# A change to a kernel

A Trainium2 kernel in raw Bass. Each change is traced through the code before it is run; then its result is given, and at the end why.

## The inputs

From the reference program:

~~~python
D_MODEL = 1024
BATCH = 1
SEQ = 256
DEPTH = 2
N_MIXERS = 2
ROPE_THETA = 500000.0
ROT_DIM = 16
Q_BLOCK = 128
NORM_EPS = 1e-6
NEG_INF = -1e30
DA_HEAD_DIM = 64
DA_V_DIM = 2 * DA_HEAD_DIM
DA_HEADS = D_MODEL // DA_V_DIM
NSA_HEAD_DIM = 64
NSA_HEADS = D_MODEL // NSA_HEAD_DIM
NSA_KV_GROUPS = 2
NSA_HEADS_PER_GROUP = NSA_HEADS // NSA_KV_GROUPS
NSA_CMP_BLOCK = 32
NSA_CMP_STRIDE = 16
NSA_CMP_HIDDEN = 4 * NSA_HEAD_DIM
NSA_SEL_BLOCK = 64
NSA_TOP_N = 16
NSA_WINDOW = 512
NSA_FORCE = 1e4
NSA_IN_DIM = NSA_HEADS * NSA_HEAD_DIM + 6 * NSA_KV_GROUPS * NSA_HEAD_DIM + 3 * NSA_HEADS
MOE_GROUPS = 4
MOE_EXPERTS_PER_GROUP = 8
MOE_EXPERTS = MOE_GROUPS * MOE_EXPERTS_PER_GROUP
MOE_TOP_K = 2
MOE_HIDDEN = D_MODEL // 4
N_MEM = 256
MLSTM_HEADS = 4
MLSTM_HEAD_DIM = D_MODEL // 16
MLSTM_WIDTH = MLSTM_HEADS * MLSTM_HEAD_DIM
MLSTM_CHUNK = 64
MLSTM_CONV = 4
CONF_CHANNELS = D_MODEL // 4
CONF_KERNEL = 31
FOX_HEADS = 8
FOX_HEAD_DIM = D_MODEL // 16
FOX_BLOCK = 128
def setup_inputs(seed=0):
    out = dict(first_inputs(seed))
    for name, value in second_inputs(seed + 1).items():
        if name != "x":
            out[name + "_2"] = value
    return out
def setup_inputs(seed=0):
    import zlib
    import numpy as np
    out = dict(_drawn_inputs(seed))
    spreads = {}
    factors = {'nsa_cmp_pos': 4.171,
     'nsa_cmp_b1': 8.0,
     'moe_b_group': 4.867,
     'moe_b_expert': 2.715,
     'mlstm_conv_b_2': 3.1,
     'mlstm_b_i_2': 64.0,
     'conf_ln_w_2': 3.873,
     'conf_ln_b_2': 2.941,
     'norm_xattn_w_2': 4.175,
     'norm_mem_w_2': 3.564,
     'norm_final_w_2': 8.416,
     'norm_ffn_w_2': 3.726}
    for name, (base, spread) in spreads.items():
        noise = np.random.default_rng([zlib.crc32(name.encode()), seed]).standard_normal(out[name].shape)
        drawn = base * np.exp(spread * noise) if base else spread * noise
        out[name] = __import__('jax').numpy.asarray(drawn.astype(out[name].dtype))
    for name, factor in factors.items():
        out[name] = (out[name] * factor).astype(out[name].dtype)
    return out
~~~

## The kernel

This version passes the check below. Parts that the changes do not touch are left out, as marked.

~~~python
import math
from contextlib import ExitStack
import numpy as np
import concourse.bass as bass
from concourse import mybir
P = 128
D = 1024
T = 256
KC = D // P
NTILE = 256
HID = 256
NEG = -1e30
# ... lines 13 to 20 left out
LEAD = 10
FIXED = 3
TMAX = 18
NENT = 4 * (TMAX + 1)
M2 = FF2 // HID
TAIL = 6
# ... lines 27 to 32 stand in the diff
          "a1": [(4, j - 2, j + 1) for j in range(8)] + [(5, j + 8, j + 1) for j in range(8)]}
ADA_ROUTE = {"normed": (0, 3), "tokens": (3, 5), "counts": (5, 7), "gathered": (7, 8)}
F32 = mybir.dt.float32
I32 = mybir.dt.int32
ALU = mybir.AluOpType
ACT = mybir.ActivationFunctionType
AX = mybir.AxisListType
ROW_TILES = [
    [("ada_b", 96), ("c", 8), ("cmp_b1", 4), ("subln", 1)],
    [("norm_g", 32), ("final_g", 8), ("norm_mix", 16), ("norm_x", 16), ("norm_mem", 16),
     ("norm_ffn", 16), ("norm_final", 8)],
# ... lines 44 to 48 left out
for _t, _rows in enumerate(ROW_TILES):
# ... lines 50 to 53 left out
CONSTS = [("ident", P), ("mean_d", P), ("invfreq", 1), ("eps", 1), ("halfpi", 1), ("mean_128", P), ("mean_64", P),
# ... lines 55 to 147 left out
def build(nc, t):
    ctx = ExitStack()
    with ctx:
# ... lines 151 to 153 left out
        def S(name):
            if name not in sems:
                sems[name] = ctx.enter_context(nc.semaphore(name))
            return sems[name]
# ... lines 158 to 161 left out
        X = sb("X", [P, KC, T])
        H = sb("H", [P, KC, T])
        MEM = sb("MEM", [P, KC, T])
        BIG = sb("BIG", [P, 4 * KC, T])
        Q = BIG[:, 0:KC, :]
        K = BIG[:, KC:2 * KC, :]
        V = BIG[:, 2 * KC:3 * KC, :].rearrange("p (s c) t -> p s (c t)", s=2)
# ... lines 169 to 174 stand in the diff
        PICK4 = flat[:, 3072:3328].rearrange("p (s i n) -> p s i n", s=2, i=4)
        PICKW4 = flat[:, 3328:3584].rearrange("p (s i n) -> p s i n", s=2, i=4)
        PUT4 = flat[:, 3584:3840]
        YTK4 = flat[:, 3840:4864]
        SIL4 = flat[:, 4864:5120]
# ... lines 180 to 184 left out
        COUNT, SIZE, EXIST, BS, TOT, CUM, RANK, N3, HALVES, MM, M2X, C1, C2 = (
            few(i, n) for i, n in enumerate((1, 4, 4, 8, 8, 8, 8, 1, 16, 1, 1, 1, 1)))
# ... lines 187 to 198 left out
        SQ = sb("SQ", [P, KC, T])
# ... lines 200 to 208 left out
        RS = sb("RS", [P, 2, T])
# ... lines 210 to 243 left out
        PSB = [ctx.enter_context(nc.psum_tensor(f"B{i}", [P, 512], F32)) for i in range(8)]
# ... lines 245 to 251 left out
        def con(name, n=None, rows=P):
            a = CAT[name]
            return CON[0:rows, a:a + (n or dict(CONSTS)[name])]
        def col(name, i=0):
            return COLS[:, COL[name] + i:COL[name] + i + 1]
        ident = con("ident")
        def two(ap):
            return ap.rearrange("p (s t) -> p s t", s=2)
# ... lines 260 to 263 left out
        def pair(**kw):
            j = dict(kind="std", scale=0.125, mask=causal, keys=[128, 256], rows=[128, 128], turns=(0, 1),
# ... lines 266 to 296 left out
        def x_pairs():
            return [pair(q=[Q[:, h, :] for h in hs], k=[K[:, h, :] for h in hs], mask=nomask, keys=[256, 256], dv=128,
                         scale=128 ** -0.5, parts=(0, 0), outs=list(hs),
# ... lines 300 to 332 left out
        def cols8(name, l=0):
            return COLS[:, COL[name] + l * KC:COL[name] + l * KC + KC]
# ... lines 335 to 344 left out
        def nth(tag):
            return ORDER.index(tag) + 1
        def filled(tag):
            return KC * (FILLED.index(tag) + 1)
# ... lines 349 to 388 left out
        def _(sp):
            for i in range(4):
                n = sum(k for _, k in ROW_TILES[i])
                sp.dma_start(SQ[0:n, i, 0:P], t[f"rows{i}"]).then_inc(S("rows_in"), 16)
            sp.dma_start(CON[:, 0:NFIRST], t["consts"][:, 0:NFIRST]).then_inc(S("con_in"), 16)
            sp.dma_start(BIG[:, 16:24, :].rearrange("p (s c) t -> p s (c t)", s=2),
                         t["x"].rearrange("(s p) d -> p s d", p=P)).then_inc(S("x_in"), 16)
            def wait_free(holder):
# ... lines 397 to 399 left out
                if kind == "static":
                    sp.wait_ge(S("a_used"), n + 1)
            def load_unit(name, i, src):
# ... lines 403 to 406 left out
                sp.dma_start(W[:, slot, 0:width], src).then_inc(S(f"a_in{slot}"), 16)
# ... lines 408 to 411 left out
            def load_item(tag, w, u, src):
                n = UNITS[tag]
                if u >= NWIDE:
                    sp.wait_ge(S(f"f_used_{tag}"), w * n + (u - NWIDE + 1))
# ... lines 416 to 421 left out
                else:
                    last = max(k for k in range(n) if k % NWIDE == u)
                    sp.wait_ge(S(f"f_used_{tag}"), (w - 1) * n + (last + 1))
                sp.dma_start(unit(u), src).then_inc(landed(0, u)[0], 16)
            def wait_lent(tag, u):
                if tag == "m2" and u == "mem":
                    sp.wait_ge(S("a_used"), AT["x_k1", NTILES["x_k1"] - 1] + 1)
                elif tag == "m2" and u == "pre":
                    sp.wait_ge(S("scores"), BEFORE["fx1"][0] + len(ATTENDED["fx1"]))
                elif u in ("low", "high"):
                    a = {"m0": "a0", "m1": "a1", "m2": "xt1"}[tag]
                    sp.wait_ge(S("mixed"), BEFORE[a][0] + len(ATTENDED[a]))
                elif u == "sq":
                    sp.wait_ge(S("normed"), filled(tag))
                elif u == "h":
                    sp.wait_ge(S("htok_mm"), 4 * NTH[tag] + 4)
            def load_part(tag, w, part, sources):
                first = isinstance(w, int) and 3 * w + part < NCYC
                if not isinstance(w, int):
                    sp.wait_ge(S(f"f_used_{tag}"), w * 9 + (3 * part - 6))
                elif not first:
                    sp.wait_ge(S(f"f_used_{tag}"), 9 * w + 3 * part - 3 * NCYC + 3)
                units = units3(tag, w, part)
                for j, src in sources.items():
# ... lines 446 to 451 left out
                    sp.dma_start(units[j], src).then_inc(landed3(tag, w, part)[0], 16)
            def load_triple(tag, w, src):
                at = w * 3
                firsts = {j: sp.value_load(FIRST[0:1, at + j:at + j + 1] if isinstance(w, int) else FIRST[0:1, bass.ds(at + j, 1)],
# ... lines 456 to 458 left out
            def load_triples(tag, src):
# ... lines 460 to 462 left out
                sp.wait_ge(S("plan"), NTH[tag] + 1)
                for w in range(FIXED, LEAD):
                    load_triple(tag, w, src)
                triples = sp.value_load(ITEMS[0:1, 0:1], min_val=LEAD + 1, max_val=TMAX)
                with sp.Fori(LEAD, triples) as w:
                    load_triple(tag, w, src)
                if tag == "m1":
                    sp.dma_start(OTOK, t["mem"].rearrange("(s p) d -> p s d", p=P)).then_inc(S("x_in"), 16)
                sp.wait_ge(S(f"f_used_{tag}"), triples * 9)
            def load_wide(tag, src):
                order = wide_order(M2)
                for u, (c, part) in enumerate(order):
                    load_item(tag, 0, u, src[3 * c + part])
                sp.wait_ge(S("plan"), NTH[tag] + 1)
                final = sp.value_load(ITEMS[0:1, 1:2], min_val=1 + TAIL, max_val=W2 - 1)
                with sp.Fori(0, final) as before:
                    first = sp.value_load(FIRST[0:1, bass.ds(before + 1, 1)], min_val=0, max_val=3 * M2 * (E2 - 1))
                    for u, (c, part) in enumerate(order):
                        load_item(tag, before + 1, u, src[bass.ds(first + (3 * c + part), 1)].rearrange("a p n -> p (a n)"))
            def load_rest():
                sp.dma_start(CON[:, NFIRST:], t["consts"][:, NFIRST:]).then_inc(S("rest_in"), 16)
                sp.dma_start(SMW[:, :], t["small"]).then_inc(S("rest_in"), 16)
                sp.dma_start(RB[:, :, :].rearrange("p a b -> p (a b)"),
                             t["route_b"].to_broadcast([P, 108])).then_inc(S("rest_in"), 16)
                sp.dma_start(PB[:, :], t["pre_b"]).then_inc(S("rest_in"), 16)
                sp.dma_start(W2D[:, :, :, :].rearrange("p a b c -> p (a b c)"), t["cmp_w2"]).then_inc(S("rest_in"), 16)
            for run in RUNS:
# ... lines 490 to 493 left out
                else:
                    for name in run:
                        if name == "d0":
                            for c, part in chunk_order(M2):
                                load_unit("d0", (c, part), t["wf2"][3 * c + part])
                        elif name.startswith("ada"):
                            for k in range(KC):
                                load_unit(name, k, t["ada"][KC * int(name[3:]) + k])
                        else:
# ... lines 503 to 510 stand in the diff
        @block.tensor
        def _(pe):
            def mm(out, lhsT, rhs, start, stop, **kw):
                return nc.tensor.matmul(out, lhsT, rhs, start=start, stop=stop, **kw)
            pe.wait_ge(S("con_in"), 16)
            pe.wait_ge(S("rows_in"), 64)
            for i in range(4):
                n = sum(k for _, k in ROW_TILES[i])
                last = nc.tensor.transpose(PSB[3][:, i * P:i * P + n], SQ[0:n, i, 0:P], ident[0:n, 0:n])
            last.then_inc(S("cols_mm"), 1)
            def turn_in(r):
                src = V if r < 4 else OTOK
                for c in range(2):
                    for s in range(2):
                        cc = 2 * (r % 4) + c
                        last = nc.tensor.transpose(PSB[4 + r % 4][:, c * T + s * P:c * T + s * P + P],
                                                   src[:, s, cc * P:cc * P + P], ident)
# ... lines 528 to 539 left out
            def ada_turn(i):
# ... lines 541 to 543 left out
                for b in range(4):
                    last = nc.tensor.transpose(ADA_COLS[i][:, P * b:P * b + P], ADA_ROWS[i][:, P * b:P * b + P], ident)
# ... lines 546 to 558 left out
            def tile(name, i, src, tokens=False, nk=KC, fresh=None, halfway=None):
# ... lines 560 to 564 left out
                for s in range(2):
                    for k in range(nk):
                        if fresh == "heads" and s == 0:
                            pe.wait_ge(S("group_done"), k + 1)
                        elif fresh and s == 0:
                            pe.wait_ge(S("normed"), filled(fresh) - KC + k + 1)
# ... lines 571 to 586 left out
            def mean_along(tag, i):
                pe.wait_ge(S("squares"), 4 * (nth(tag) - 1) + i + 1)
                for k in ((0, 1) if i == 2 else (6, 7)):
                    last = mm(PSB[3][:, 0:T], con("mean_d"), SQ[:, k, :], k == 0, k == 7)
                if i == 3:
                    last.then_inc(S("mean_sq"), 1)
            def mean_of(tag, i):
                pe.wait_ge(S("squares"), 4 * (nth(tag) - 1) + i + 1)
                for k in (2 * i, 2 * i + 1):
                    last = mm(PSB[3][:, 0:T], con("mean_d"), SQ[:, k, :], k == 0, k == KC - 1)
                if i == 3:
                    last.then_inc(S("mean_sq"), 1)
            def norm(tag):
                for i in range(4):
                    mean_of(tag, i)
# ... lines 602 to 691 left out
            def head_mean(h):
                pe.wait_ge(S("group_sq"), h + 1)
                mm(HEADSQ[h % 2], con("mean_128"), SQ[:, 2 + h % 4, :], True, True).then_inc(S("group_mean"), 1)
# ... lines 695 to 701 left out
            def route(tag, small):
                pe.wait_ge(S("rest_in"), 80)
                a, w = SAT[small]
                for k in range(KC):
                    pe.wait_ge(S("normed"), filled(tag) - KC + k + 1)
# ... lines 707 to 959 left out
            def ffn(tag, n):
                base = AT[tag, (0, 0)]
                def gate_up(c):
# ... lines 963 to 967 left out
                    for half in range(2):
                        for s in range(2):
                            for k in range(KC):
                                if c == 0 and half == 0 and s == 0:
                                    pe.wait_ge(S("normed"), filled(tag) - KC + k + 1)
# ... lines 973 to 992 left out
            def cmp_mlps():
# ... lines 994 to 1007 left out
                nc.tensor.transpose(PSB[6][:, P:2 * P], H1ROWS, ident).then_inc(S("cmp_out"), 1)
# ... lines 1009 to 1057 left out
            for b in range(2):
                for kt in range(2):
                    last = nc.tensor.transpose(PSB[7][:, (2 * b + kt) * P:(2 * b + kt) * P + P],
                                               K[:, 3 + 2 * b, kt * P:kt * P + P], ident)
# ... lines 1062 to 1072 left out
            norm("f1")
            for k in range(KC):
                last = mm(PSB[2][:, 0:T], GAIN2[:, k:k + 1].to_broadcast([P, P]), SQ[:, k, :], k == 0, k == KC - 1)
            last.then_inc(S("mean_sq"), 1)
# ... lines 1077 to 1079 left out
            for l in range(2):
                if l:
                    norm("x1")
                inn = f"mix_in{l}"
                a, w = SAT[f"pre{l}"]
                for k in range(KC):
                    pe.wait_ge(S("normed"), filled(f"x{l}") - KC + k + 1)
                    for r, (c0, c1) in enumerate(((0, 4), (4, 8), (8, 16))):
                        last = mm(PSB[2][BLK * r:BLK * r + c1 - c0, 0:T], SMW[:, a + k * w + c0:a + k * w + c1], H[:, k, :],
                                  k == 0, k == KC - 1)
                last.then_inc(S("pre_mm"), 1)
                for i in range(4):
                    tile(inn, i, H)
                    if l == 0 and i == 0:
                        norm("mem")
                pe.wait_ge(S("pre_rows"), l + 1)
                for r in range(2):
                    for s in range(2):
                        last = nc.tensor.transpose(PSB[6][:, (2 * r + s) * 4:(2 * r + s) * 4 + 4],
                                                   PRE[0:4, 5 + r, s * P:s * P + P], ident[0:4, 0:4])
                last.then_inc(S("mcol_mm"), 1)
                tile(inn, 4, H, tokens=True)
                tile(inn, 5, H)
# ... lines 1103 to 1105 left out
                tile(inn, 6, H)
# ... lines 1107 to 1109 left out
                tile(inn, 7, H)
                turn(1)
                mix(0)
                tile(inn, 8, H)
                mix(1)
                tile(inn, 9, H)
# ... lines 1116 to 1118 left out
                tile(inn, 10, H, tokens=True)
                scores(1)
                group_mean(f"gm{l}", "mean_64", 1)
                tile(inn, 11, H, tokens=True)
# ... lines 1123 to 1125 left out
                tile(f"x_v{l}", 0, H, tokens=True, fresh=f"mem{l}")
# ... lines 1127 to 1130 left out
                tile(f"x_v{l}", 1, H, tokens=True)
# ... lines 1132 to 1138 left out
                tile(f"x_k{l}", 0, H)
# ... lines 1140 to 1143 left out
                for c in range(2):
                    last = mm(LNVAR, con("mean_256"), SQ[:, 6 + c, :], c == 0, c == 1)
                last.then_inc(S("ln_mm"), 1)
                tile(f"x_k{l}", 1, H)
# ... lines 1148 to 1156 left out
                tile(f"x_q{l}", 0, H, fresh=f"xa{l}")
                mean_along(f"xa{l}", 3)
                tile(f"x_q{l}", 1, H, halfway=scores_of_the_first)
# ... lines 1160 to 1172 left out
                tile(f"x_o{l}", 2, O, nk=4)
                tile(f"x_o{l}", 3, O, nk=4)
                mean_along(tag, 2)
                mean_along(tag, 3)
                if l == 0:
                    ffn(tag, M2)
# ... lines 1179 to 1196 stand in the diff
            def lin(name, i, out, func=ACT.Copy):
                act.wait_ge(S("a_used"), AT[name, i] + 1)
                fn(out, two(PSB[(LIN0[name] + i) % 2][:, :]), func).then_inc(S("lin_act"), 1)
            def inverse_root(out, mean, name, count):
                fn(out, mean, ACT.Ln, bias=con("eps")).then_inc(S(name), 1)
                act.wait_ge(S(name), 2 * count - 1)
                fn(out, out, ACT.Exp, scale=-0.5).then_inc(S(name), 1)
            def norm_root(tag):
                act.wait_ge(S("mean_sq"), nth(tag))
                inverse_root(RS[:, 1 if tag == "mem" else 0, :], PSB[3][:, 0:T], "rms", nth(tag))
# ... lines 1207 to 1209 left out
            def norm_shift(tag):
                _, dst, _, shift = NORMS[tag]
                if shift is not None:
                    for c in range(KC):
                        act.wait_ge(S("scaled"), shifted(tag) + c + 1)
                        fn(dst[:, c, :], SQ[:, c, :], ACT.Identity, bias=shift[:, c:c + 1]).then_inc(
                            S("normed"), 1)
            def norm(tag):
                norm_root(tag)
                norm_shift(tag)
            def copy_in(r):
                act.wait_ge(S("x_tr"), r + 1)
                dst = X if r < 4 else MEM
                fn(dst[:, 2 * (r % 4):2 * (r % 4) + 2, :], two(PSB[4 + r % 4][:, :]), ACT.Copy).then_inc(
                    S("x_cp"), 1)
            def ada_copy(i):
# ... lines 1226 to 1228 left out
                fn(ADA_ROWS[i], PSB[1][:, :], ACT.Copy).then_inc(S("ada_copied"), 1)
            def steps(tag):
                pairs = ATTENDED[tag]
                p0, o0 = BEFORE[tag]
                def exps(p):
                    x, a = pairs[p], ATT[:, p % 3]
                    act.wait_ge(S("masked"), p0 + p + 1)
                    if x["kind"] == "cmp":
                        fn(a[:, :, :, 0:15], a[:, :, :, 0:15], ACT.Exp).then_inc(S("exps"), 1)
                        return
                    for u in range(2):
                        for qt in range(2):
                            w = a[:, u, qt, 0:x["keys"][qt]]
                            if x["kind"] == "ml":
                                h = x["h"] + u
                                last = fn(w, w, ACT.Exp, bias=MCOL[:, 0, qt, h:h + 1])
                            else:
                                last = fn(w, w, ACT.Exp, bias=NM[:, p % 2, u, qt:qt + 1],
                                          accum_out=SUM[:, p % 2, u, qt:qt + 1])
                    last.then_inc(S("exps"), 1)
                def transposed(p):
# ... lines 1250 to 1253 left out
                    for u in x["turns"]:
                        bank = [PSB[6], PSB[2]][u]
                        for kt, kr in enumerate(x["rows"]):
                            q0 = 0 if full(x, kt, 0) else P
                            last = fn(PT[0:kr, u, kt, q0:T], bank[0:kr, kt * T + q0:kt * T + T], ACT.Copy)
                    last.then_inc(S("turned_out"), 1)
                def outputs(p):
# ... lines 1261 to 1263 left out
                    for u, out in enumerate(x["outs"]):
                        fn(O[:, out, :], out_bank(tag, p, u)[:, 0:T], ACT.Copy).then_inc(S("outputs"), 1)
# ... lines 1266 to 1286 left out
            def head_root(h):
# ... lines 1288 to 1290 left out
                inverse_root(RS[:, h % 2, :], HEADSQ[h % 2], "group_rms", h + 1)
            def group_mean(tag, n):
                for r in range(n):
# ... lines 1294 to 1296 left out
                    inverse_root(RS[:, :, :], two(PSB[3][:, :]), "group_rms", GROUPED[tag] + r + 1)
            def route(tag):
                act.wait_ge(S("re"), NTH[tag] + 1)
                fn(RV[:, 6:8, :], RV[:, 4:6, :], ACT.Exp).then_inc(S("rx"), 1)
                if tag != "m2":
                    act.wait_ge(S("rg"), NTH[tag] + 1)
                    fn(R1[:, :, 0:4], R1[:, :, 0:4], ACT.Exp).then_inc(S("rx"), 1)
            def tokens(tag):
                for r in range(4):
                    act.wait_ge(S("htok_mm"), 4 * NTH[tag] + r + 1)
                    fn(HTOK[:, :, r * T:(r + 1) * T], two(PSB[4 + r][:, :]), ACT.Copy).then_inc(
                        S("htok"), 1)
            def moe_triples(tag):
                tokens(tag)
                def gathered(w):
                    act.wait_ge(S(f"gath_{tag}"), w + 1)
                    for b in range(2):
                        last = fn(HG4[:, 4 * b:4 * b + 4, :].rearrange("p k n -> p (k n)"), PSB[2 + b][:, :], ACT.Copy)
                    last.then_inc(S(f"hg_{tag}"), 1)
                def triple(w):
# ... lines 1317 to 1321 left out
                    fn(AT4.rearrange("p h n -> p (h n)"), PSB[1][:, 0:T], ACT.Copy).then_inc(S(f"at_{tag}"), 1)
                    fn(PUT4, PSB[1][:, T:2 * T], ACT.Copy).then_inc(S(f"put_{tag}"), 1)
                    gathered(w + 1)
                    act.wait_ge(S(f"f_used_{tag}"), w * 9 + 9)
                    for half in range(2):
                        fn(YTK4[:, 512 * half:512 * half + 512], PSB[4 + half][:, :], ACT.Copy).then_inc(
# ... lines 1328 to 1337 left out
            def moe_wide(tag):
# ... lines 1339 to 1346 left out
                def put(w):
                    act.wait_ge(S(f"put_mm_{tag}"), w + 1)
                    fn(PUT.rearrange("p q t -> p (q t)"), PSB[6][:, :], ACT.Copy).then_inc(S(f"put_{tag}"), 1)
# ... lines 1350 to 1386 left out
            def ffn(tag, n):
                base = AT[tag, (0, 0)]
                for c in range(n):
# ... lines 1390 to 1392 left out
                    fn(A1[:, c % 2, :, :], two(PSB[2 * (c % 2)][:, :]), ACT.Silu).then_inc(S(f"silu_{tag}"), 1)
# ... lines 1394 to 1403 left out
            fn(CACT[:, :, :], cols8("c").unsqueeze(2).to_broadcast([P, KC, BLK]), ACT.Silu).then_inc(S("cact"), 1)
# ... lines 1405 to 1410 left out
            fn(COS[:, :], SM[:, 0, 0, :], ACT.Sin, scale=-1.0, bias=con("halfpi")).then_inc(S("tables"), 1)
            root_tables()
            act.wait_ge(S("angles_dots"), 3)
            fn(LAM[:, 2:4], LAM[:, 0:2], ACT.Exp).then_inc(S("tables"), 1)
# ... lines 1415 to 1428 left out
            norm("n1")
# ... lines 1430 to 1438 left out
            for kv in range(2):
                for s in range(2):
                    last = fn(H1G[:, kv, s, :], PSB[6][:, P + (2 * kv + s) * 32:P + (2 * kv + s) * 32 + 30],
                              ACT.Gelu_apprx_tanh, bias=H1[:, kv, s, 0:1])
# ... lines 1443 to 1445 left out
            fn(KVT[:, :, :, :].rearrange("p a b c -> p (a b c)"), PSB[7][:, :], ACT.Copy).then_inc(S("kvt"), 1)
            attend("a1")
            norm("m1")
# ... lines 1449 to 1451 left out
            act.wait_ge(S("mean_sq"), nth("f1"))
            fn(RS[:, 0, :], PSB[3][:, 0:T], ACT.Ln, bias=con("eps")).then_inc(S("rms"), 1)
            act.wait_ge(S("rms"), 2 * nth("f1") - 1)
            fn(RS[:, 1, :], RS[:, 0, :], ACT.Exp, scale=-1.0).then_inc(S("f1_mean"), 1)
            fn(RS[:, 0, :], RS[:, 0, :], ACT.Exp, scale=-0.5).then_inc(S("rms"), 1)
            act.wait_ge(S("f1_mean"), 2)
            fn(RS[:, 1, :], RS[:, 1, :], ACT.Ln, bias=con("eps")).then_inc(S("rms"), 1)
            act.wait_ge(S("rms"), 2 * nth("x0") - 1)
            fn(RS[:, 1, :], RS[:, 1, :], ACT.Exp, scale=-0.5).then_inc(S("rms"), 1)
            for r in range(4, 8):
                copy_in(r)
            for l in range(2):
                if l:
                    norm("x1")
# ... lines 1466 to 1468 left out
                for r, rows in enumerate((4, 4, 8)):
                    last = fn(PRE[0:rows, r, :], PSB[2][BLK * r:BLK * r + rows, 0:T], ACT.Copy)
                last.then_inc(S("pre"), 1)
                act.wait_ge(S("pre_abs"), l + 1)
                fn(PRE[:, 7:9, :], PRE[:, 7:9, :], ACT.Exp, scale=-1.0).then_inc(S("pre_ln"), 1)
                act.wait_ge(S("pre_ln"), 2 * l + 1)
                fn(PRE[:, 7:9, :], PRE[:, 7:9, :], ACT.Ln, bias=con("ones", 1, rows=8)).then_inc(S("pre_ln"), 1)
                lin(name, 0, K[:, 2:4, :])
                if l == 0:
                    act.wait_ge(S("normed"), filled("x0"))
# ... lines 1479 to 1490 left out
                fn(MCOL[:, 0, :, :], PSB[6][:, 0:8].rearrange("p (s h) -> p s h", s=2), ACT.Copy,
                   scale=-1.0).then_inc(S("mcol"), 1)
                fn(MCOL[:, 1, :, :], PSB[6][:, 8:16].rearrange("p (s h) -> p s h", s=2), ACT.Exp,
                   scale=-1.0).then_inc(S("mcol"), 1)
# ... lines 1495 to 1524 left out
                inverse_root(RS[:, 0, :], LNVAR, "ln_rs", l + 1)
                act.wait_ge(S("ln_out"), l + 1)
                for c in range(2):
                    last = fn(O[:, 2 + c, :], LNM[:, c, :], ACT.Silu, scale=col("ln_w", 2 * l + c),
                              bias=col("ln_b", 2 * l + c))
# ... lines 1530 to 1534 left out
                norm(f"xa{l}")
# ... lines 1536 to 1541 left out
                outputs(1)
                tag = "d0" if l == 0 else "m2"
                norm(tag)
                if l == 0:
                    ffn(tag, M2)
                else:
# ... lines 1548 to 1557 stand in the diff
            def link(ins):
                pool_n[0] += 1
                ins.then_inc(S("pool_done"), 1)
                pool.wait_ge(S("pool_done"), pool_n[0])
            pool.wait_ge(S("f1_mean"), 1)
            nc.gpsimd.memset(PRE[:, :, :], 0.0).then_inc(S("pre_zero"), 1)
# ... lines 1564 to 1585 left out
        def _(dve):
# ... lines 1587 to 1592 left out
            def squares_of(tag, i):
                src, c = NORMS[tag][0], 2 * i
                v.tensor_tensor(SQ[:, c:c + 2, :], src[:, c:c + 2, :], src[:, c:c + 2, :],
                                ALU.mult).then_inc(S("squares"), 1)
            def norm_squares(tag):
                for i in range(4):
                    if tag in ("n0", "mem"):
                        dve.wait_ge(S("x_cp"), i + 1 if tag == "n0" else i + 5)
                    squares_of(tag, i)
            def norm_apply(tag, root=RS[:, 0, :]):
                src, dst, gain, shift = NORMS[tag]
                dve.wait_ge(S("rms"), 2 * nth(tag))
                for c in range(KC):
                    ins = v.scalar_tensor_tensor(out=(dst if shift is None else SQ)[:, c, :], in0=src[:, c, :],
                                                 scalar=gain[:, c:c + 1], in1=root,
                                                 op0=ALU.mult, op1=ALU.mult)
                    ins.then_inc(S("normed" if shift is None else "scaled"), 1)
                if shift is None:
                    dve.wait_ge(S("normed"), filled(tag))
            def norm(tag):
                norm_squares(tag)
                norm_apply(tag)
            def ada_take(i):
# ... lines 1616 to 1623 left out
                for part, gain in ((1, 0), (4, 1), (7, 2), (10, 3)):
                    if part // 2 == i:
                        link(v.scalar_tensor_tensor(out=AG[:, gain, :], in0=MODS[:, part * KC:part * KC + KC], scalar=1.0,
                                                    in1=cols8("norm_g", gain), op0=ALU.add, op1=ALU.mult))
            def rope(tag, pairs):
                for r, (x, _) in enumerate(pairs):
                    dve.wait_ge(S("rope_mm"), ROPED[tag] + r + 1)
                    v.tensor_tensor(PR[:, r % 2, :, :], two(PSB[4 + r % 2][:, :]), over2(SIN[:, :]), ALU.mult)
                    link(v.tensor_tensor(x, x, over2(COS[:, :]), ALU.mult))
                    v.tensor_tensor(x, x, PR[:, r % 2, :, :], ALU.add).then_inc(S("rope_use"), 1)
            def steps(tag):
                pairs = ATTENDED[tag]
                p0, o0 = BEFORE[tag]
                def front(p):
# ... lines 1638 to 1642 left out
                    if x["kind"] == "cmp":
                        few, top = a[:, :, :, 0:15], MX[:, p % 2, :, :]
                        for u in range(2):
                            ins = v.scalar_tensor_tensor(out=a[:, u, :, 0:15], in0=two(bank[u][:, :])[:, :, 0:15], scalar=x["scale"],
                                                         in1=two(con("cmp_mask"))[:, :, 0:15], op0=ALU.mult, op1=ALU.add)
                        link(ins)
                        link(v.tensor_reduce(top, few, AX.X, ALU.max))
# ... lines 1650 to 1652 left out
                    for u in range(2):
                        for qt in range(2):
# ... lines 1655 to 1657 left out
                            else:
                                ins = v.tensor_tensor_reduce(
                                    out=a[:, u, qt, 0:kk], in0=bank[u][:, qt * T:qt * T + kk], in1=x["mask"][qt],
                                    scale=x["scale"], scalar=-3e38, op0=ALU.add, op1=ALU.max,
# ... lines 1662 to 1666 left out
                def back(p):
# ... lines 1668 to 1670 left out
                    if x["kind"] == "ml":
                        for u in range(2):
                            for qt in range(2):
                                kk = x["keys"][qt]
                                ins = v.tensor_tensor_reduce(
                                    out=a[:, u, qt, 0:kk], in0=PSB[4 + u][:, qt * T:qt * T + kk],
                                    in1=a[:, u, qt, 0:kk], scale=x["scale"], scalar=0.0, op0=ALU.mult,
# ... lines 1678 to 1726 left out
            def head_square(h):
# ... lines 1728 to 1730 left out
                v.tensor_tensor(SQ[:, 2 + h % 4, :], O[:, h, :], O[:, h, :], ALU.mult).then_inc(S("group_sq"), 1)
# ... lines 1732 to 1735 left out
            def residual(name, i, gate=None):
# ... lines 1737 to 1750 left out
                if tag.startswith("xa"):
                    for k in (c, c + 1):
                        v.tensor_scalar(H[:, k, :], X[:, k, :], NORMS[tag][2][:, k:k + 1], None, ALU.mult).then_inc(
# ... lines 1754 to 1756 left out
                else:
                    link(v.tensor_tensor(SQ[:, c:c + 2, :], X[:, c:c + 2, :], X[:, c:c + 2, :], ALU.mult))
                    dve.wait_ge(S("squares"), 4 * (nth(tag) - 1) + i)
                    v.tensor_tensor(SQ[:, 0:2, :], SQ[:, 0:2, :], SQ[:, c:c + 2, :], ALU.add).then_inc(S("squares"), 1)
# ... lines 1761 to 1839 left out
            def moe_triples(tag, gate):
# ... lines 1841 to 1902 left out
                def who_is_where():
# ... lines 1904 to 1914 left out
                    v.tensor_reduce(HOT[:, 4, :], HOT[:, 0:4, :].rearrange("p a n -> p n a"), AX.X, ALU.add).then_inc(
# ... lines 1916 to 1969 left out
            def moe_wide(tag):
# ... lines 1971 to 1996 left out
                def plan(part):
# ... lines 1998 to 2051 left out
                    elif part == 1:
                        for s in range(2):
                            link(v.tensor_tensor(by_block(rest), each(POS[:, s, 0:sets]), by_block(full), ALU.subtract))
                            link(v.tensor_tensor(got, hot, by_item(rest), ALU.mult))
                            link(v.tensor_reduce(IPOS[:, s, 0:wmax], got, AX.X, ALU.add))
                            link(v.tensor_copy(by_block(small), each(CTOK[:, s, 0:sets])))
                            link(v.tensor_tensor(got, hot, by_item(small), ALU.mult))
                            link(v.tensor_reduce(IWT[:, s, 0:wmax], got, AX.X, ALU.add))
                    else:
# ... lines 2061 to 2063 left out
                        link(v.tensor_reduce(WRK[:, 288:288 + wmax], got, AX.X, ALU.add))
# ... lines 2065 to 2089 left out
                def item(w, many, before=None, final=False):
                    if before is None:
                        v.memset(YB, 0.0).then_inc(S(f"y_{tag}"), 1)
                    for s, now in enumerate(steps):
# ... lines 2094 to 2117 left out
                many = dve.value_load(ITEMS[0:1, 0:1], min_val=1, max_val=wmax - TAIL - 1)
                with dve.Fori(0, many) as before:
                    item(before + 1, True, before)
                for p, big in enumerate(TAIL_BIG):
                    item(many + (p + 1), big, many + p, p == TAIL - 1)
                final = many + TAIL
# ... lines 2124 to 2131 stand in the diff
                    dve.wait_ge(S(f"silu_{tag}"), c + 1)
                    if c >= 2:
                        dve.wait_ge(S("a_used"), base + after_down(n, c - 2))
                    v.tensor_tensor(A2[:, c % 2, :, :], A1[:, c % 2, :, :], two(PSB[2 * (c % 2) + 1][:, :]),
                                    ALU.mult).then_inc(S(f"up_{tag}"), 1)
                dve.wait_ge(S("a_used"), base + after_down(n, n - 1))
                for b in range(4):
                    link(v.tensor_tensor(X[:, 2 * b:2 * b + 2, :], two(PSB[4 + b][:, :]),
                                         X[:, 2 * b:2 * b + 2, :], ALU.add))
                    squares_of("x1", b)
# ... lines 2142 to 2162 left out
            for i in range(2):
                ins = v.tensor_tensor_reduce(out=PR[:, 0, i, 0:64], in0=LAMR[:, 128 * i:128 * i + 64],
                                             in1=LAMR[:, 128 * i + 64:128 * i + 128], scale=1.0, scalar=0.0,
# ... lines 2166 to 2174 left out
            norm_apply("n0")
            dve.wait_ge(S("normed"), filled("n0"))
# ... lines 2177 to 2187 left out
            norm_apply("m0")
# ... lines 2189 to 2192 left out
            norm_apply("n1")
# ... lines 2194 to 2221 left out
            norm_apply("m1")
            route("m1", 1, 36)
            moe_triples("m1", mods(1, 5))
            for i in range(4):
                c = 2 * i
                v.tensor_tensor(SQ[:, c:c + 2, :], X[:, c:c + 2, :], X[:, c:c + 2, :],
                                ALU.mult).then_inc(S("squares"), 1 if i < 3 else 5)
            dve.wait_ge(S("rms"), 2 * nth("f1"))
            for c in range(KC):
                if c == 5:
                    dve.wait_ge(S("mean_sq"), nth("x0"))
                    dve.wait_ge(S("f1_mean"), 1)
                    v.tensor_tensor(RS[:, 1, :], RS[:, 1, :], PSB[2][:, 0:T], ALU.mult).then_inc(S("f1_mean"), 1)
                v.scalar_tensor_tensor(out=X[:, c, :], in0=X[:, c, :], scalar=cols8("final_g")[:, c:c + 1],
                                       in1=RS[:, 0, :], op0=ALU.mult, op1=ALU.mult).then_inc(S("normed"), 1)
            dve.wait_ge(S("normed"), filled("f1"))
            for l in range(2):
                norm_apply(f"x{l}", RS[:, 1 - l, :])
                if l == 0:
                    norm_squares("mem")
                    dve.wait_ge(S("mean_sq"), nth("mem"))
# ... lines 2243 to 2249 left out
                for r, rows in enumerate((4, 4, 8)):
# ... lines 2251 to 2280 left out
                if l == 0:
                    dve.wait_ge(S("rms"), 2 * nth("mem"))
                    for c in range(KC):
                        v.tensor_tensor(MEM[:, c, :], MEM[:, c, :], RS[:, 1, :], ALU.mult).then_inc(S("normed"), 1)
                    dve.wait_ge(S("normed"), filled("mem"))
# ... lines 2286 to 2296 left out
                link(v.tensor_tensor(O[:, 0:2, :], O[:, 0:2, :], RS[:, :, :], ALU.mult))
# ... lines 2298 to 2304 left out
                for c in range(KC):
                    v.tensor_scalar(H[:, c, :], MEM[:, c, :], cols8("norm_mem", l)[:, c:c + 1], None,
                                    ALU.mult).then_inc(S("normed"), 1)
# ... lines 2308 to 2313 left out
                v.tensor_tensor(SQ[:, 6:8, :], LNM[:, :, :], LNM[:, :, :], ALU.mult).then_inc(S("ln_sq"), 1)
                back(3)
                dve.wait_ge(S("ln_rs"), 2 * l + 2)
                v.tensor_tensor(LNM[:, :, :], LNM[:, :, :], over2(RS[:, 0, :]), ALU.mult).then_inc(
# ... lines 2318 to 2321 left out
                dve.wait_ge(S("rms"), 2 * nth(f"xa{l}"))
                for i in range(2):
                    n = AT[f"x_q{l}", i]
                    dve.wait_ge(S("a_used"), n + 1)
                    v.tensor_tensor(Q[:, 2 * i:2 * i + 2, :], two(PSB[(LIN0[f"x_q{l}"] + i) % 2][:, :]),
                                    over2(RS[:, 0, :]), ALU.mult).then_inc(S("lin_dve"), 1)
# ... lines 2328 to 2332 left out
                for i in range(4):
                    residual(f"x_o{l}", i)
                tag = "d0" if l == 0 else "m2"
                norm_apply(tag)
                if l == 0:
                    ffn(tag, M2)
# ... lines 2339 to 2345 stand in the diff
    c["ident"][i, i] = 1.0
    c["mean_d"][:] = 1.0 / D
    c["mean_128"][:] = 1.0 / 128
    c["mean_256"][:] = 1.0 / 256
    c["mean_64"][:] = (i[:, None] // 64 == i[None, :] // 64) / 64.0
    for p in range(P):
# ... lines 2352 to 2368 left out
    c["eps"][:] = EPS
# ... lines 2370 to 2386 left out
    both = np.stack([w.reshape(e, KC, P, m, HID) for w in (gate, up)], axis=4)
# ... lines 2388 to 2390 left out
def lay_out(x):
# ... lines 2392 to 2396 left out
    rows = {"ada_b": r(x["ada_b"]), "c": r(x["c"]), "cmp_b1": r(x["nsa_cmp_b1"]), "subln": r(x["diff_subln_g"]),
            "norm_g": r(x["norm_g"]), "final_g": r(x["final_g"]), "norm_mix": r(x["norm_mix_w_2"]),
            "norm_x": r(x["norm_xattn_w_2"]), "norm_mem": r(x["norm_mem_w_2"]), "norm_ffn": r(x["norm_ffn_w_2"]),
            "norm_final": r(x["norm_final_w_2"]), "conf_w": r(x["conf_conv_w_2"]), "ml_w": r(x["mlstm_conv_w_2"]),
            "ml_b": r(x["mlstm_conv_b_2"]), "conf_b": r(x["conf_conv_b_2"]), "ln_w": r(x["conf_ln_w_2"]),
            "ln_b": r(x["conf_ln_b_2"]), "ml_norm": r(x["mlstm_norm_w_2"]), "cmp_pos": r(x["nsa_cmp_pos"])}
    for i, names in enumerate(ROW_TILES):
# ... lines 2404 to 2455 left out
~~~

## The check

Each version is built for the chip and then run in the instruction-level simulator with its race detector on. The run must end, and the outputs must be finite and agree with the reference within bounds. A version can fail by a data race, a semaphore race, a deadlock, NaN or inf, wrong values, a read of memory that it has not written, or a refusal by the build. The simulator fills memory that was never written with NaN and refuses most reads of bytes that still belong to an earlier tile. The race detector takes semaphore waits and drains, with what follows from them, as order. Queue order serves between TensorE's matmuls and transposes, except in the row-tile case below; on another engine it does not order a compute instruction's write after an earlier compute instruction's read, whatever the distance. It also counts as data races, when nothing orders them, two engines on one PSUM bank and 32-partition quadrant, reads included; two matmuls from different row tiles of one tiling mode into one bank and quadrant; and two Pool instructions in which different Q7 cores both read or both write the same 16 partitions, the cores being counted from each operand's start partition. A wait on an engine's compute instruction covers its earlier compute instructions. Most reads of SBUF or PSUM bytes last written under another tensor's name are refused, padding included.

## Change 1, to the kernel above

~~~diff
--- before.py
+++ after.py
@@ -27,6 +27,7 @@
 W2 = 17
 FEW = 64
 CANDS = 3 * E2
+LAST = (0, 2, 1, 3)
 NFREE = 2048
 SETS_ADA = 2 * 6 * D // NFREE
 ADA_IN = {"a0": [(1, -2, 2), (1, -1, 4), (1, 0, 6), (1, 1, 8), (2, 3, 3), (2, 4, 6), (2, 5, 8)],
@@ -169,6 +170,7 @@
         O = BIG[:, 3 * KC:4 * KC, :]
         OTOK = O.rearrange("p (s c) t -> p s (c t)", s=2)
         YTOK = Q.rearrange("p (s c) t -> p s (c t)", s=2)
+        by_pair = lambda ap: ap.rearrange("p (q a t) -> p q a t", q=2, a=2)
         flat = BIG[:, :, :].rearrange("p c t -> p (c t)")
         HTOK = flat[:, 0:2048].rearrange("p (s d) -> p s d", s=2)
         HG4 = flat[:, 2048:3072].rearrange("p (k n) -> p k n", k=KC)
@@ -503,8 +505,9 @@
                             load_group(name)
                             if name == "diff_q":
                                 load_rest()
-            for r in range(4):
-                sp.wait_ge(S("y_out"), r + 1)
+            for j, r in enumerate(LAST):
+                sp.wait_ge(S("y_out"), j // 2 + 1)
+                sp.wait_ge(S("normed"), filled("y") + j // 2 + 1)
                 sp.dma_start(t["out"].rearrange("(s p) d -> p s d", p=P)[:, :, r * T:(r + 1) * T],
                              YTOK[:, :, r * T:(r + 1) * T]).then_inc(S("out_done"), 16)
             sp.wait_ge(S("out_done"), 64)
@@ -1179,18 +1182,29 @@
                 else:
                     route(tag, "route2")
                     moe_wide(tag)
-            for j, i in enumerate((0, 2, 1, 3)):
+            def mean_of_tokens(j):
                 pe.wait_ge(S("squares"), 4 * (nth("y") - 1) + j + 1)
-                for k in (2 * i, 2 * i + 1):
-                    last = mm(PSB[3][:, 0:T], con("mean_d"), SQ[:, k, :], k == 0, k == KC - 1)
-            last.then_inc(S("mean_sq"), 1)
-            for r in range(4):
-                pe.wait_ge(S("normed"), filled("y") - KC + 2 * r + 2)
+                for k in (2 * LAST[j], 2 * LAST[j] + 1):
+                    for s in range(2):
+                        last = mm(PSB[2 + s][:, 0:2], SQ[:, k, s * P:s * P + P], con("mean_d")[:, 0:2], k == 0, k == KC - 1)
+                return last
+            def turn_out(j):
+                r = LAST[j]
+                pe.wait_ge(S("normed"), filled("y") - KC + 2 * j + 2)
                 for s in range(2):
                     for c in range(2):
-                        last = nc.tensor.transpose(PSB[4 + r][:, s * T + c * P:s * T + c * P + P],
-                                                   H[:, 2 * r + c, s * P:s * P + P], ident)
+                        a = T * (j % 2) + c * P
+                        last = nc.tensor.transpose(PSB[4 + 2 * (j // 2) + s][:, a:a + P], H[:, 2 * r + c, s * P:s * P + P],
+                                                   ident)
                 last.then_inc(S("y_tr"), 1)
+            mean_of_tokens(0)
+            mean_of_tokens(1)
+            turn_out(0)
+            turn_out(1)
+            mean_of_tokens(2)
+            mean_of_tokens(3).then_inc(S("mean_sq"), 1)
+            turn_out(2)
+            turn_out(3)
         @block.scalar
         def _(act):
             fn = nc.scalar.activation
@@ -1548,10 +1562,16 @@
                     route(tag)
                     moe_wide(tag)
                 root_tables()
-            norm("y")
-            for r in range(4):
-                act.wait_ge(S("y_tr"), r + 1)
-                fn(YTOK[:, :, r * T:(r + 1) * T], two(PSB[4 + r][:, :]), ACT.Copy).then_inc(S("y_out"), 1)
+            act.wait_ge(S("mean_sq"), nth("y"))
+            fn(RS[:, 0, 0:1], PSB[2][:, 0:1], ACT.Ln, bias=con("eps"))
+            fn(RS[:, 0, 1:2], PSB[3][:, 0:1], ACT.Ln, bias=con("eps")).then_inc(S("rms"), 1)
+            act.wait_ge(S("rms"), 2 * nth("y") - 1)
+            fn(RS[:, 0, 0:2], RS[:, 0, 0:2], ACT.Exp, scale=-0.5).then_inc(S("rms"), 1)
+            act.wait_ge(S("rms"), 2 * nth("y"))
+            for b in range(2):
+                act.wait_ge(S("y_tr"), 2 * b + 2)
+                fn(by_pair(YTOK[:, 0, :])[:, :, b, :], two(PSB[4 + 2 * b][:, :]), ACT.Copy,
+                   scale=RS[:, 0, 0:1]).then_inc(S("y_out"), 1)
         @block.gpsimd
         def _(pool):
             pool_n = [0]
@@ -2124,8 +2144,12 @@
                 for r in range(2):
                     added(final, r)
                     dve.wait_ge(S(f"added_{tag}"), final * 4 + (2 * r + 2))
-                    squares_of("y", r)
-                    squares_of("y", r + 2)
+                    for i in (r, r + 2):
+                        squares_of("y", i)
+                    for i in (r, r + 2):
+                        for c in (2 * i, 2 * i + 1):
+                            v.tensor_scalar(H[:, c, :], X[:, c, :], cols8("norm_final")[:, c:c + 1], None,
+                                            ALU.mult).then_inc(S("normed"), 1)
             def ffn(tag, n):
                 base = AT[tag, (0, 0)]
                 for c in range(n):
@@ -2339,7 +2363,11 @@
                 else:
                     route(tag, 2, E2)
                     moe_wide(tag)
-            norm_apply("y")
+            dve.wait_ge(S("rms"), 2 * nth("y"))
+            for b in range(2):
+                dve.wait_ge(S("y_tr"), 2 * b + 2)
+                v.tensor_scalar(by_pair(YTOK[:, 1, :])[:, :, b, :], two(PSB[5 + 2 * b][:, :]), RS[:, 0, 1:2], None,
+                                ALU.mult).then_inc(S("normed"), 1)
 def constants():
     c = {n: np.zeros((P, k), np.float32) for n, k in CONSTS}
     i = np.arange(P)
~~~

### Trace

1. The hunks, in order.
- `LAST = (0, 2, 1, 3)`: a constant.
- `by_pair`: a view of 1024 columns as `p q a t`, q=2, a=2, t=256.
- SP: output DMAs in `LAST` order, with new waits on `y_out` and `normed`.
- PE: `mean_of_tokens` writes `PSB[2 + s][:, 0:2]`; `turn_out` transposes H into banks 4 to 7; it touches `squares`, `normed`, `y_tr`, `mean_sq`.
- ACT: `norm("y")` is removed. Ln and Exp go into `RS[:, 0, 0:2]`, and scaled copies go from banks 4 and 6 into `YTOK[:, 0, :]`.
- DVE `moe_wide`: eight `tensor_scalar` writes of H from X, each incrementing `normed`.
- DVE tail: `norm_apply("y")` is removed. Scaled copies go from banks 5 and 7 into `YTOK[:, 1, :]`, incrementing `normed`.

2. DVE counts. Let B = 4*(nth("y")-1) and F = `filled("y")`. Trip r=0 runs `squares_of` for i=0 and 2 (`squares` B+1, B+2), then H chunks 0, 1, 4, 5 (`normed` F-7 to F-4). Trip r=1 runs i=1 and 3 (B+3, B+4), then chunks 2, 3, 6, 7 (F-3 to F). The removed `norm_apply("y")` and `norm_shift` gave eight increments, and eight remain. X is read after the wait on `added_{tag}`. The tail copies give F+1 and F+2.

3. Do the PE waits name the right chunks? `mean_of_tokens(j)` waits for B+j+1 and reads chunks 2*LAST[j] and the next one: j=0 reads 0,1; j=1 reads 4,5; j=2 reads 2,3; j=3 reads 6,7. `turn_out(j)` waits for F-8+2j+2: j=0 needs F-6 (chunks 0,1; r=0), j=1 F-4 (4,5; r=2), j=2 F-2 (2,3; r=1), j=3 F (6,7; r=3). Each matches step 2.

4. The mean matmul. lhsT is `SQ[:, k, s*P:s*P+P]`, [128 features, 128 tokens]; rhs is two columns of 1/D; the output is [128 tokens, 2], fp32 in PSUM. k runs 0,1,4,5,2,3,6,7, so start is on the first and stop on the last. Could the second start wipe the first group? The Trainium skill, "PSUM — Partial Sum Buffer", states that a first matmul clears the written bits of its own bank only. s=0 uses bank 2 and s=1 bank 3. The interleaved transposes write banks 4 to 7, so both sums survive.

5. Layout. j=0 writes banks 4+s at columns 0..255 with r=0; j=1 writes the same banks at 256..511 with r=2. j=2 and j=3 write banks 6+s with r=1 and r=3. `by_pair(...)[:, :, b, :]` selects columns q*512 + b*256, that is r = 2q+b. For b=0 this gives r=0 and 2, from banks 4 (s=0, ACT) and 5 (s=1, DVE). For b=1 it gives r=1 and 3, from banks 6 and 7. Shapes are [128, 2, 256] on both sides. The scale `RS[:, 0, s:s+1]` holds one value per token partition of half s. The result is X times gain times inverse root, the product the old path formed. Every column read in banks 4 to 7 is written first.

6. Banks 2 and 3 against ACT's reads. ACT waits on `mean_sq` at nth("y"), raised by the last matmul of `mean_of_tokens(3)`; a wait covers PE's earlier instructions, so bank 2 is complete too. Afterwards PE writes only banks 6 and 7. Does the new write of bank 2 follow that bank's last reader in `moe_wide`? It waits on `squares` B+1, which follows `added(final, 0)`. The bank-2 users inside `moe_wide` are left out.

7. Banks 4 to 7 against readers. ACT reads bank 4 and DVE bank 5 after `y_tr` reaches 2, while PE may still write 6 and 7: all different banks. Banks 6 and 7 are read after `y_tr` reaches 4. No two engines share a bank here.

8. A removed wait. Before, every transpose came after `normed` values raised behind `rms`, hence behind all four `squares` and both `added` trips. Now `turn_out(0)` and `turn_out(1)` wait only for F-6 and F-4, raised in trip r=0, before `added(final, 1)` is issued. They write all of banks 4 and 5, both token halves. If `added(final, 1)`, or an ACT copy feeding it, reads bank 4 or 5, nothing printed orders it against these writes. The dense `ffn` adds its result from `PSB[4 + b]`, but the body of `added` and its banks are left out. The printed part shows only `put` reading bank 6. Banks 6 and 7 are written after `squares` B+4, which follows `added(final, 1)` and the wait on `added_{tag}`. The printed lines show no conflicting reader of banks 4 and 5.

9. H, write after read. DVE now writes H earlier. PE readers in this phase are the token transposes counted by `htok_mm` and the router. Both come ahead of the items whose results `added(final, r)` consumes. H may also be lent as a weight unit (`u == "h"` in `wait_lent`). SQ is lent in a like way, and `squares_of("y", ...)` already wrote it at this point. Whether a matmul of the final item still reads an H unit during trip r=0 depends on the wait inside `added`, which is left out.

10. The RS chain on ACT. The first Ln carries no increment. The second increments `rms` to 2n-1, with n = nth("y"), and the wait on it covers both Ln writes before Exp reads them. Exp gives 2n; ACT waits for 2n before using the scale, and DVE waits for 2n as well. The last earlier reader of `RS[:, 0, :]` is DVE's `norm_apply("m2")`, ordered through `squares` and `mean_sq`. The mean plus eps is positive, so Ln is finite.

11. YTOK writes. YTOK aliases Q in BIG. ACT wrote it before; DVE now writes half 1, a disjoint region, under the same tensor. Both engines' copies follow `rms` 2n, which follows `squares` B+4 and so both `added` trips. The old ordering against earlier BIG readers is kept by that chain.

12. SP. j=0 and 1 wait for `y_out` 1 and `normed` F+1, then send r=0 and 2, both written by b=0. j=2 and 3 wait for 2 and F+2, then send r=1 and 3. Could F+1 be met by another increment? All increments in this phase come from DVE in queue order, and only the b=0 copy gives F+1. `out_done` reaches 64 from four DMAs.

13. Is there a cycle? PE needs only `squares` and `normed` up to F, which DVE raises before its wait on `rms`. ACT needs `mean_sq` and `y_tr`, both from PE. DVE's tail needs `rms` and `y_tr`. PE's new code follows its own `moe_wide`, so `added(final, 1)` is not blocked. No cycle forms.

14. Legality. DVE `tensor_scalar` has one PSUM tensor input and an SBUF pointer scalar; ACT Copy with pointer `scale` reads PSUM and writes SBUF. The Trainium skill, "ScalarE: Activation LUTs", allows scale as a per-partition pointer. No memory is added.

15. Weighing. Counts, layout and values agree on every trip, and no fault follows from the printed lines. The riskiest new access is the early transpose into banks 4 and 5. It is closed by `pe.wait_ge(S("normed"), filled("y") - KC + 2 * j + 2)` against everything up to trip r=0, and it stays open only against unprinted readers in trip r=1. The early H writes are the second exposure. If the version fails, a data race is the likely form; the forecast is a pass.

Verdict before the run: it passes the check (chance of passing: 66 in 100).

### Result

The version passed the check. It also gave the right result on a Trainium2 chip.

## Why change 1 passed

A near version failed with a data race:

~~~text
PsumBankConflict: PSUM bank conflict (core 0): DVE READ(B4) and the earlier Activation READ(B4) both use PSUM bank 4, partitions 0-31, and nothing orders them: the earlier instruction is Activation instruction #895 and engine DVE is only synchronized with Activation instructions through #894.
Prior Instruction I-14820 : ACT Activation wait:S[y_tr]>=1 out=[dt.float32@BIG_set:[[8192, 128], [1, 256]]] in=[dt.float32@B4_set:[[512, 128], [1, 256]], 0, dt.float32@RS_set:[[512, 128], [1, 1]], 0] func=ActivationFunctionType.Copy  update:S[y_out]++1
[cut]
~~~

From that version to this one (the hunks that bear on the fault; 2 others are left out):

~~~diff
--- before.py
+++ after.py
@@ -1193,14 +1194,16 @@
                 for s in range(2):
                     for c in range(2):
-                        last = nc.tensor.transpose(PSB[4 + r][:, s * T + c * P:s * T + c * P + P],
-                                                   H[:, 2 * r + c, s * P:s * P + P], ident)
+                        a = T * (j % 2) + c * P
+                        last = nc.tensor.transpose(PSB[4 + 2 * (j // 2) + s][:, a:a + P], H[:, 2 * r + c, s * P:s * P + P],
+                                                   ident)
                 last.then_inc(S("y_tr"), 1)
             mean_of_tokens(0)
             mean_of_tokens(1)
             turn_out(0)
+            turn_out(1)
             mean_of_tokens(2)
             mean_of_tokens(3).then_inc(S("mean_sq"), 1)
-            for j in range(1, 4):
-                turn_out(j)
+            turn_out(2)
+            turn_out(3)
         @block.scalar
         def _(act):
@@ -1566,7 +1569,8 @@
             fn(RS[:, 0, 0:2], RS[:, 0, 0:2], ACT.Exp, scale=-0.5).then_inc(S("rms"), 1)
             act.wait_ge(S("rms"), 2 * nth("y"))
-            for j, r in enumerate(LAST):
-                act.wait_ge(S("y_tr"), j + 1)
-                fn(YTOK[:, 0, r * T:(r + 1) * T], PSB[4 + r][:, 0:T], ACT.Copy, scale=RS[:, 0, 0:1]).then_inc(S("y_out"), 1)
+            for b in range(2):
+                act.wait_ge(S("y_tr"), 2 * b + 2)
+                fn(by_pair(YTOK[:, 0, :])[:, :, b, :], two(PSB[4 + 2 * b][:, :]), ACT.Copy,
+                   scale=RS[:, 0, 0:1]).then_inc(S("y_out"), 1)
         @block.gpsimd
         def _(pool):
@@ -2361,7 +2365,7 @@
                     moe_wide(tag)
             dve.wait_ge(S("rms"), 2 * nth("y"))
-            for j, r in enumerate(LAST):
-                dve.wait_ge(S("y_tr"), j + 1)
-                v.tensor_scalar(YTOK[:, 1, r * T:(r + 1) * T], PSB[4 + r][:, T:2 * T], RS[:, 0, 1:2], None,
+            for b in range(2):
+                dve.wait_ge(S("y_tr"), 2 * b + 2)
+                v.tensor_scalar(by_pair(YTOK[:, 1, :])[:, :, b, :], two(PSB[5 + 2 * b][:, :]), RS[:, 0, 1:2], None,
                                 ALU.mult).then_inc(S("normed"), 1)
 def constants():
~~~

The tail splits the final scaling between two engines: ACT scales token half 0 and DVE half 1, both reading transposed results from PSUM. Both are released by `rms` and `y_tr`, and neither waits on the other's copy. The rule is in the check's text and in the message: two engines on one bank and quadrant conflict, reads included. The Trainium skill, "PSUM — Partial Sum Buffer", agrees: a ScalarE read beside a VectorE read collides even on disjoint columns.

The near version transposed into `PSB[4 + r][:, s * T + c * P:...]`, so both halves shared a bank. For r=0 ACT read `PSB[4 + r][:, 0:T]` and DVE `PSB[4 + r][:, T:2 * T]`, both after `y_tr` 1. The message names that ACT read of B4, I-14820, Activation #895. DVE was synchronized only through #894, likely the Exp that raises `rms`.

This version selects the bank by half: `PSB[4 + 2 * (j // 2) + s]`. ACT reads banks 4 and 6, DVE banks 5 and 7. Each bank holds two blocks, so the waits become `2 * b + 2` on `y_tr`, and no bank is read before both are written. The kernel before the change also wrote `PSB[4 + r]`, but ACT alone read it.

The trace in hindsight. The forecast was right. Steps 5 and 7 decided it: banks 4 and 6 go to ACT, banks 5 and 7 to DVE, behind `y_tr` 2 and 4. Step 15 ranked the early transposes into banks 4 and 5 as riskiest, whereas the near version failed on the two readers that step 7 closed. Steps 6, 8 and 9 rested on left-out lines: the bank-2 users in `moe_wide`, the body of `added`, and H as a lent unit. The race detector's pass settles those three for the check's inputs; other item counts in `moe_wide` are not run.

To carry over. When a PSUM evacuation is split between ScalarE and VectorE, list the bank each engine reads on every trip: with no wait between them, disjoint columns of one bank and quadrant still conflict. Check also that each reader's wait counts every TensorE write into its bank and quadrant, except a write that is itself ordered after the read.
